# A change to a kernel

A Trainium2 kernel in raw Bass. Each change is traced through the code before it is run; then its result is given, and at the end why.

## The inputs

From the reference program:

~~~python
D_MODEL = 1024
BATCH = 1
SEQ = 512
DEPTH = 2
DEC_BATCH = 1
DEC_SEQ = 512
PAST_LEN = 128
HEAD_DIM = 128
N_MEM = 256
MEM_HEADS = 4
MEM_WIDTH = MEM_HEADS * HEAD_DIM
DIL_GROUPS = ((128, 1), (512, 4), (2048, 16))
DIL_HEADS = 8
DIL_WIDTH = DIL_HEADS * HEAD_DIM
GLA_HEADS = 4
GLA_DK = D_MODEL // 2 // GLA_HEADS
GLA_DV = D_MODEL // GLA_HEADS
GLA_KW = GLA_HEADS * GLA_DK
GLA_VW = GLA_HEADS * GLA_DV
GLA_RANK = 16
GLA_TAU = 16.0
GLA_CHUNK = 64
BRANCH_A = DIL_WIDTH + MEM_WIDTH
BRANCH_B = GLA_VW + MEM_WIDTH
IN_A = 3 * len(DIL_GROUPS) * DIL_WIDTH + MEM_WIDTH + BRANCH_A
IN_B = 2 * GLA_KW + GLA_VW + 2 * GLA_RANK + MEM_WIDTH + BRANCH_B
N_A = (DEPTH + 1) // 2
N_B = DEPTH // 2
EPS = 1e-6
NEG = -1e30
kernel_name = 'hybrid_dilated_gla_memory_encoder'
F32 = jnp.float32
_drawn_inputs = setup_inputs
def setup_inputs(seed: int = 0) -> dict:
    key = jax.random.key(seed)
    ks = jax.random.split(key, 24)
    def w(k, shape, fan_in):
        return jax.random.normal(k, shape, F32) * (fan_in ** -0.5)
    def gain(k, shape):
        return 1.0 + 0.02 * jax.random.normal(k, shape, F32)
    return {
        'x_prompt': jax.random.normal(ks[0], (BATCH, SEQ, D_MODEL), F32),
        'x_sample': jax.random.normal(ks[1], (DEC_BATCH, DEC_SEQ, D_MODEL), F32),
        'mem_prompt': jax.random.normal(ks[2], (BATCH, N_MEM, D_MODEL), F32),
        'mem_sample': jax.random.normal(ks[3], (DEC_BATCH, N_MEM, D_MODEL), F32),
        'a_ln': gain(ks[4], (N_A, D_MODEL)),
        'a_win': w(ks[5], (N_A, D_MODEL, IN_A), D_MODEL),
        'a_mln': gain(ks[6], (N_A, D_MODEL)),
        'a_wmem': w(ks[7], (N_A, D_MODEL, 2 * MEM_WIDTH), D_MODEL),
        'a_wout': w(ks[8], (N_A, BRANCH_A, D_MODEL), BRANCH_A),
        'b_ln': gain(ks[9], (N_B, D_MODEL)),
        'b_win': w(ks[10], (N_B, D_MODEL, IN_B), D_MODEL),
        'b_wg_f': w(ks[11], (N_B, GLA_RANK, GLA_KW), GLA_RANK),
        'b_bg_f': 0.1 * jax.random.normal(ks[12], (N_B, GLA_KW), F32),
        'b_wg_b': w(ks[13], (N_B, GLA_RANK, GLA_KW), GLA_RANK),
        'b_bg_b': 0.1 * jax.random.normal(ks[14], (N_B, GLA_KW), F32),
        'b_onorm': gain(ks[15], (N_B, GLA_DV)),
        'b_mln': gain(ks[16], (N_B, D_MODEL)),
        'b_wmem': w(ks[17], (N_B, D_MODEL, 2 * MEM_WIDTH), D_MODEL),
        'b_wout': w(ks[18], (N_B, BRANCH_B, D_MODEL), BRANCH_B),
        'lnf': gain(ks[19], (D_MODEL,)),
    }
def setup_inputs(seed=0):
    import zlib
    import numpy as np
    out = dict(_drawn_inputs(seed))
    spreads = {}
    factors = {'a_ln': 8.0,
     'a_mln': 8.0,
     'b_ln': 3.149,
     'b_bg_f': 4.2,
     'b_bg_b': 11.96,
     'b_onorm': 55.752,
     'b_mln': 23.995,
     'lnf': 8.049}
    for name, (base, spread) in spreads.items():
        noise = np.random.default_rng([zlib.crc32(name.encode()), seed]).standard_normal(out[name].shape)
        drawn = base * np.exp(spread * noise) if base else spread * noise
        out[name] = __import__('jax').numpy.asarray(drawn.astype(out[name].dtype))
    for name, factor in factors.items():
        out[name] = (out[name] * factor).astype(out[name].dtype)
    return out
~~~

## The kernel

This version passes the check below. Parts that the changes do not touch are left out, as marked.

~~~python
from contextlib import ExitStack
import numpy as np
import concourse.bass as bass
from concourse import mybir
F32 = mybir.dt.float32
F32R = mybir.dt.float32r
U32 = mybir.dt.uint32
ALU = mybir.AluOpType
ACT = mybir.ActivationFunctionType
AX = mybir.AxisListType.X
P = 128
D = 1024
KC = D // P
SEQ = 512
NS = 2
TOK = NS * SEQ
NT = TOK // P
HD = 128
NMEM = 256
MT = NS * NMEM
DIL_HEADS = 8
DIL_W = DIL_HEADS * HD
NG = 3
MEM_HEADS = 4
MEM_W = MEM_HEADS * HD
RES = 4
# ... lines 27 to 29 left out
FC = BRANCH // P
GLA_HEADS = 4
GDV = 256
# ... lines 33 to 55 left out
def need(engine, semaphore, count):
    if not isinstance(count, int) or count > 0:
        engine.wait_ge(semaphore, count)
# ... lines 59 to 64 left out
    act.activation(out, out, ACT.Exp, scale=-0.5).then_inc(root, 1)
# ... lines 66 to 74 left out
def build(nc, A):
    with ExitStack() as top:
        def sb(name, shape, dt=F32, stack=top):
            return stack.enter_context(nc.sbuf_tensor(name, shape, dt))
# ... lines 79 to 88 left out
        z_ps = [ps("z_ps0", 512), ps("z_ps1", 512)]
        s_ps = ps("s_ps", 1024)
        t_ps = ps("t_ps", 1024)
# ... lines 92 to 94 left out
        ones = sb("ones", [P, P])
        gains = sb("gains", [P, 5, KC])
# ... lines 97 to 106 left out
        h_done, hh_done, hl_pool, hl_dve, diag_done, row_done = (
            sem("norm_" + n) for n in ("h_done", "hh_done", "hl_pool", "hl_dve", "diag_done", "row_done"))
        acc_whole = sem("acc_whole")
        x_stored, mt_stored = sem("x_stored"), sem("mt_stored")
        dil_stored = sem("dil_y_stored")
        wv_in = [sem("wv_in0"), sem("wv_in1")]
        k_scratch = scratch("k_scratch", (P, MEM_HEADS, MT))
# ... lines 114 to 119 left out
        def w_view(w, col):
            return w.rearrange("(k p) c -> p k c", p=P)[:, :, bass.ds(col, P)]
        def w_load(sp, w, col, slot, j, nk=KC):
# ... lines 123 to 133 left out
        def unit(pe, j, slot, s, hi, lo, width=SEQ, nk=KC, arrival=None):
# ... lines 135 to 140 left out
            for k in range(nk):
                if arrival is not None:
                    pe.wait_ge(arrival, k + 1)
                pe.matmul(z_ps[s][:, 0:width], w_hi[slot][:, k, :], hi[k][:, tok], start=(k == 0), stop=False)
                pe.matmul(z_ps[s][:, 0:width], w_hi[slot][:, k, :], lo[k][:, tok], start=False, stop=False)
                mm = pe.matmul(z_ps[s][:, 0:width], w_lo[slot][:, k, :], hi[k][:, tok], start=False,
                               stop=(k == nk - 1))
            mm.then_inc(z_ready[s], 1)
        def silu_pair(act, j, outs):
            for s in range(NS):
                act.wait_ge(z_ready[s], j + 1)
                act.activation(outs[s], z_ps[s][:], ACT.Silu).then_inc(z_free[s], 1)
# ... lines 153 to 192 left out
        def op_split_hi(act, j, i, u):
            if i in (0, 5, 6):
                act.wait_ge(raw_in[{0: 2, 5: 3, 6: 4}[i]], 16 * j + 16)
            else:
                act.wait_ge(s_sum, 4 * j + {1: 1, 2: 2, 3: 4, 4: 3}[i])
            need(act, prod, OPS * j + i + 1 - RING)
            act.activation(op_ring(w_hi, u), op_raw[i], ACT.Copy).then_inc(hi_op, 1)
        def op_split_lo(eng, j, i, u):
            eng.wait_ge(hi_op, OPS * j + i + 1)
            eng.tensor_tensor(op_ring(w_lo, u), op_raw[i], op_ring(w_hi, u).bitcast(F32), ALU.subtract).then_inc(lo_op, 1)
        def product(pe, h_hi, h_lo, j, p, i, u, arrival=None):
            out = {0: CHAIN[p], 1: CROSS, 2: CHAIN[p], 3: CROSS, 4: CHAIN[p], 5: SINGLE[p], 6: CHAIN[p]}[i]
            if i == 0 and p in (0, 4):
                need(pe, z_dve, 3 * j)
            if i == 0 and 0 < p < 4:
                need(pe, z_act, 4 * j - 4)
            if i == 1:
                need(pe, z_dve, 3 * j - 2)
            if i in (2, 3, 4):
                pe.wait_ge(z_act, 4 * j + i - 1)
            if i == 5 and p == 0:
                need(pe, z_act, 4 * j)
            if i == 5 and 0 < p < 4:
                need(pe, z_dve, 3 * j)
            if i == 5 and p == 4:
                need(pe, z_act, 4 * j - 4)
            if i == 6:
                pe.wait_ge(z_dve, 3 * j + 2)
            pe.wait_ge(lo_op, OPS * j + i + 1)
            a_hi, a_lo = op_ring(w_hi, u), op_ring(w_lo, u)
            for k in range(4):
                if arrival is not None:
                    arrival(i, k)
                first = k == 0 and i in (0, 1, 5)
                pe.matmul(out, a_hi[:, k, :], h_hi[:, i, k, :], start=first, stop=False, skip_group_check=True)
                pe.matmul(out, a_hi[:, k, :], h_lo[:, i, k, :], start=False, stop=False, skip_group_check=True)
                mm = pe.matmul(out, a_lo[:, k, :], h_hi[:, i, k, :], start=False, stop=(k == 3), skip_group_check=True)
            mm.then_inc(prod, 1)
# ... lines 231 to 233 left out
        def norm_split(tag, xT, acc, gain, hi, lo, first_chunk, st):
            NB, N = 4, NS * KC
            rstd, var, tmp = (sb(f"{tag}_{n}", [P, NT], stack=st) for n in ("rstd", "var", "tmp"))
            diag = sb(f"{tag}_diag", [P, NT, P], stack=st)
# ... lines 238 to 240 left out
            banks = (o_ps, v_ps)
# ... lines 242 to 249 left out
            def low_part(eng, n):
                k, s = n // NS, n % NS
                eng.wait_ge(hh_done, n + 1)
# ... lines 253 to 257 left out
            def _(act):
                root_start(act, rstd[:], var[:], var_done, root, M0)
                split_hi(act, first_chunk, first_chunk // 2, first_chunk % 2)
                for n in range(N):
                    k, s = n // NS, n % NS
                    act.wait_ge(h_done, n + 1)
                    act.activation(hi[:, k, toks[s]], h[n % NB][:], ACT.Copy).then_inc(hh_done, 1)
# ... lines 265 to 267 left out
            def _(pe):
                for t in range(NT):
                    pe.wait_ge(acc_whole, t // 4 + 1)
                    mm = pe.matmul(z_ps[1][:, t:t + 1], acc[0][:, t * P:(t + 1) * P], ones[:, 0:1], start=True,
                                   stop=True)
                mm.then_inc(sum_done, 1)
                for t in range(NT):
                    pe.wait_ge(diag_done, t + 1)
                    pe.matmul(banks[t // 4][:, t % 4 * P:(t % 4 + 1) * P], ones[:], diag[:, t, :], start=True, stop=True)\
                        .then_inc(row_done, 1)
# ... lines 278 to 281 left out
                for n in range(N):
                    k, s = n // NS, n % NS
                    low_part_done(pe, n)
                    pe.matmul(z_ps[s][:], w_hi[slot][:, k, :], hi[:, k, toks[s]], start=(k == 0), stop=False)
                    pe.matmul(z_ps[s][:], w_hi[slot][:, k, :], lo[:, k, toks[s]], start=False, stop=False)
                    mm = pe.matmul(z_ps[s][:], w_lo[slot][:, k, :], hi[:, k, toks[s]], start=False, stop=(k == KC - 1))
                    if k == KC - 1:
                        mm.then_inc(z_ready[s], 1)
            @block.vector
            def _(dve):
# ... lines 292 to 295 left out
                dve.tensor_scalar(var[:], z_ps[1][:, 0:NT], 1.0 / D, EPS, ALU.mult, ALU.add).then_inc(var_done, 1)
                root_refine(dve, rstd[:], var[:], tmp[:], root, step, M0)
                dve.wait_ge(step, 4 * (M0 + 1))
                for t in range(NT):
                    dve.tensor_scalar(diag[:, t, :], ident[:], rstd[:, t:t + 1], None, ALU.mult).then_inc(diag_done, 1)
                split_lo(dve, first_chunk, first_chunk % 2)
                for n in range(N + 2):
                    if n < N:
# ... lines 304 to 306 left out
                        if n < NS:
                            dve.wait_ge(row_done, (s + 1) * NT // NS)
                        out, x, r = h[n % NB][:], xT[:, k, toks[s]], banks[s][:]
                        dve.scalar_tensor_tensor(out=out, in0=x, scalar=gains[:, gain, k:k + 1], in1=r,
                                                 op0=ALU.mult, op1=ALU.mult).then_inc(h_done, 1)
                    if n >= 2 and on_dve(n - 2):
                        low_part(dve, n - 2).then_inc(hl_dve, 1)
                split_lo(dve, first_chunk + 1, (first_chunk + 1) % 2)
            @block.gpsimd
            def _(pool):
                for n in range(N):
                    if not on_dve(n):
                        low_part(pool, n).then_inc(hl_pool, 1)
# ... lines 320 to 330 stand in the diff
            names = [f"row_in{i}" for i in range(NR)] + [f"wk_in{i}" for i in range(MEM_HEADS)] + [
                "turned", "moved0", "moved1", "sq_done", "diag_done", "row_done", "m_row_done", "hs_done", "sums_done", "hh_done",
                "hl_done", "gains_turned", "gains_moved", "mg_done", "kv_done", "kv_moved", "kv_out0", "kv_out1"]
            pro_sems = [nc.alloc_semaphore("pro_" + n) for n in names]
            row_in, wk_in = pro_sems[:NR], pro_sems[NR:NR + MEM_HEADS]
# ... lines 336 to 351 stand in the diff
                eng.wait_ge(hs_done, at + ks)
            def operand_ready(eng, o, b):
                if o in SUMS:
                    eng.wait_ge(sums_done, 2 * SUMS.index(o) + b + 1)
                else:
                    d, s = {0: (0, 0), 3: (1, 1), 5: (1, 0)}[o]
                    scaled_done(eng, d, s, 2 * b + 2)
            @block.sync
            def _(sp):
                def row(t):
                    need(sp, turned, t + 1 - NR)
# ... lines 363 to 382 stand in the diff
                pool.memset(half_col[:], 0.5)
                pool.memset(cell[0][:], 0.0).then_inc(aux_in, 1)
                op_split_lo(pool, 0, 0, 0)
                for n in range(1, 5):
                    weight_sum(pool, 0, n)
                for i in range(1, RING):
                    op_split_lo(pool, 0, i, i)
                for n in range(1, 5):
                    weight_sum(pool, 1, n)
            @block.tensor
            def _(pe):
                def turn(t):
                    pe.wait_ge(row_in[t % NR], 16 * (t // NR) + 16)
                    for b in range(2):
                        need(pe, moved[b], t - 1)
                    dst = (s_ps, t_ps)[t % 2]
                    for k in range(KC):
                        tr = pe.transpose(dst[:, k * P:(k + 1) * P], rows[t % NR][:, k * P:(k + 1) * P], ident[:])
# ... lines 401 to 466 stand in the diff
                    for b in range(2):
# ... lines 468 to 474 stand in the diff
                    if n >= 2:
                        act.wait_ge(kv_out[n % 2], 16 * (n // 2))
                    act.activation(out_row[n % 2], src, ACT.Copy).then_inc(kv_moved, 1)
                    act.wait_ge(kv_moved, n + 1)
# ... lines 479 to 524 stand in the diff
                def row(t):
                    evac(dve, lambda o, i: dve.tensor_copy(o, i), t, 1)
                def variance(g):
                    dve.wait_ge(sq_done, 4 * g + 4)
                    dve.tensor_scalar(var[:, GROUPS[g]], sums[:, GROUPS[g]], 1.0 / D, EPS, ALU.mult, ALU.add).then_inc(var_done, 1)
                def refine(g):
                    c = GROUPS[g]
# ... lines 532 to 538 stand in the diff
                def scale(d, s):
# ... lines 540 to 546 stand in the diff
                        o, i = (a[:, k, :].rearrange("p (r i) -> p r i", r=RES) for a in (o, x))
                        r = banks[s][:].rearrange("p (i r) -> p r i", r=RES)
                        dve.scalar_tensor_tensor(out=o, in0=i, scalar=gains[:, 0, 4 * d + k:4 * d + k + 1], in1=r,
                                                 op0=ALU.mult, op1=ALU.mult).then_inc(hs_done, 1)
                def sums_of(o):
                    for b in range(2):
                        h = slice(2 * b, 2 * b + 2)
                        if o == 1:
                            scaled_done(dve, 0, 1, 2 * b + 2)
                            args = place[1][:, h, :], x12[:, h, :], b11[:, h, :]
# ... lines 557 to 624 stand in the diff
        def outs(qkv, p, c, s, bank, natural):
            tile = qkv[:, PLACE[p][c], s * SEQ:(s + 1) * SEQ]
            if not natural or (p, c) not in ((0, 0), (0, 1), (3, 0)):
                return [(tile, bank)]
            o, b = tile.rearrange("p (i r) -> p i r", r=RES), bank.rearrange("p (r i) -> p i r", r=RES)
            if (p, c) == (0, 0):
                return [(o, b)]
            by = P // 2 // RES
            return [(o[:, 0:by, :], b[:, P - by:P, :]), (o[:, by:P, :], b[:, 0:P - by, :])]
        def evict_act(act, qkv, j, p, i, natural, func=ACT.Copy):
            c, s, bank = {0: (0, 0, CHAIN[p]), 1: (1, 1, CROSS), 2: (0, 1, CHAIN[p]), 6: (1, 0, CHAIN[p])}[i]
            act.wait_ge(prod, OPS * j + i + 1)
            for o, b in outs(qkv, p, c, s, bank, natural):
                part = act.activation(o, b, func)
            part.then_inc(z_act, 1)
        def evict_dve(dve, qkv, j, p, i, natural):
            c, s, bank = {3: (0, 1, CROSS), 4: (1, 1, CHAIN[p]), 5: (0, 0, SINGLE[p])}[i]
            dve.wait_ge(prod, OPS * j + i + 1)
            dve.wait_ge(z_act, 4 * j + {3: 3, 4: 2, 5: 1}[i])
            for o, b in outs(qkv, p, c, s, bank, natural):
                part = dve.tensor_tensor(o, o, b, ALU.add)
            part.then_inc(z_dve, 1)
        def dilated(qkv, work, h_hi, h_lo, y_stored, ended):
            with ExitStack() as st:
                q0, k0 = qkv[:, 0, :], qkv[:, 1, :]
                x = [work[:, s * 8 * 2 * P:(s + 1) * 8 * 2 * P].rearrange("p (t k) -> p t k", t=8) for s in range(NS)]
                v = work[:, 4096:4096 + NG * NT * HD].rearrange("p (g t e) -> p g t e", g=NG, t=NT)
                bias = work[:, 7168:8192].rearrange("p (n k) -> p n k", n=4)
                gate = qkv[:, 2, :]
                mx = sb("mx", [P, 2, 2], stack=st)
                nat = [sb(f"nat{s}", [P, RES, 2], stack=st) for s in range(NS)]
                both = [sb(f"both{s}", [P, 2, RES, 2], stack=st) for s in range(NS)]
                top_, inv = (sb(n, [P, RES], stack=st) for n in ("top", "inv"))
                down, part = (sb(n, [P, 2, RES], stack=st) for n in ("down", "part"))
# ... lines 659 to 669 left out
                TPS = SEQ // P
# ... lines 671 to 677 left out
                def cols(h, p):
                    if h is None:
                        return (QKV_A + p * HD, GATE_A + DIL_W + p * HD)
                    first = [(0, DIL_W), (3 * DIL_W, 4 * DIL_W), (6 * DIL_W, 7 * DIL_W), (2 * DIL_W, 5 * DIL_W),
# ... lines 682 to 684 left out
                def _(sp):
# ... lines 686 to 694 left out
                    sp.dma_start(bias, A["c_bias"]).then_inc(bias_in, 16)
# ... lines 696 to 706 left out
                    for c in range(2):
                        sp.dma_start(w_raw[c][:, 0:KC, :], w_view(A["a_wmem"][0], MEM_W + c * HD)).then_inc(wv_in[c], 16)
                @block.gpsimd
                def _(pool):
# ... lines 711 to 718 left out
                    def factors_out(h, s):
                        pool.wait_ge(fac_done, ordinal(h, s) + 1)
                        pool.dma_start(fac_mem[s].rearrange("(i r) -> i r", r=RES), fac[s][:, 0, :]).then_inc(fac_out, 16)
# ... lines 722 to 724 left out
                    def next_slopes(h):
                        pool.wait_ge(max_done, NT * h + NT)
                        pool.tensor_tensor(bias.rearrange("p r k -> p (r k)"), bias.rearrange("p r k -> p (r k)"),
                                           half_col[:].to_broadcast([P, 8 * P]), ALU.mult).then_inc(bias_ready, 1)
# ... lines 729 to 756 left out
                def _(pe):
# ... lines 758 to 776 left out
                    def turn_probs(h, n):
                        which, half = n // 2, n % 2
# ... lines 779 to 797 left out
                    def weighted_values(h, s):
# ... lines 799 to 808 left out
                        for r in range(TPS):
                            for g in (1, 2):
                                mm = pe.matmul(o_ps[:, r * P:(r + 1) * P], v[:, g, s * TPS + r, :],
# ... lines 812 to 837 left out
                def _(act):
                    def exps(h, n):
                        s, t = 1 - n // TPS, n % TPS
                        act.wait_ge(neg_done, NT * h + n + 1)
                        act.activation(x[s][:, t, :], x[s][:, t, :], ACT.Exp, bias=nat[s][:, t, 0:1],
                                       accum_out=nat[s][:, t, 1:2])
                        act.activation(x[s][:, TPS + t, :], x[s][:, TPS + t, :], ACT.Exp, bias=both[s][:, 1, t, 0:1],
                                       accum_out=both[s][:, 1, t, 1:2]).then_inc(exp_done, 1)
# ... lines 846 to 848 left out
                    def move_probs(h, n):
                        which, half = n // 2, n % 2
# ... lines 851 to 1219 left out
        def memory_b(hi, lo, mix_stored, mix_count, y_stored, spare):
            i, tag = 1, "b"
            with ExitStack() as st:
# ... lines 1223 to 1244 left out
                Q, K, V, G = range(MEM_C)
# ... lines 1246 to 1340 left out
                def _(act):
# ... lines 1342 to 1359 left out
                    def move(h, n):
# ... lines 1361 to 1372 left out
                        if c == Q:
                            out, src = q[:, s * SEQ:(s + 1) * SEQ], z_ps[s][:]
                        else:
                            out, src = (kT if c == K else vT)[:, s * NMEM:(s + 1) * NMEM], z_ps[s][:, 0:NMEM]
# ... lines 1377 to 1414 left out
                def _(dve):
# ... lines 1416 to 1457 left out
                    def memory_rows(b):
                        for k in range(b * KC // 2, (b + 1) * KC // 2):
                            if k % 2 == 0:
                                dve.wait_ge(mh_in[k // 2], 16 if k else 32)
                            need(dve, ml_done, k - 1)
                            dve.scalar_tensor_tensor(out=m_g[k % 2][:], in0=m_hat[:, k, :], scalar=gains[:, 2 * i + 1, k:k + 1],
                                                     in1=m_row[:], op0=ALU.mult, op1=ALU.mult)\
                                .then_inc(mg_done, 1)
                            dve.wait_ge(mh_done, k + 1)
                            dve.tensor_tensor(m_lo[:, k, :], m_g[k % 2][:], m_hi[:, k, :].bitcast(F32), ALU.subtract)\
                                .then_inc(ml_done, 1)
                    def head(h, before, last):
                        for n in range(2 * MEM_C):
# ... lines 1471 to 1478 left out
                            if n == 7:
                                dve.wait_ge(vtr_done, h + 1)
                                need(dve, pv_done, NS * h)
                                dve.tensor_copy(v[:], v_ps[:].rearrange("p (t e) -> p t e", e=HD)).then_inc(v_ready, 1)
# ... lines 1483 to 1499 left out
        def output_projection(i, xT, acc, acc_last, y_a, y_b, st):
# ... lines 1501 to 1509 left out
            sq_done, acc_done = sem(f"{tag}out_sq_done"), sem(f"{tag}out_acc_done")
# ... lines 1511 to 1537 left out
            def _(pool):
# ... lines 1539 to 1543 left out
                def add(c, b):
                    pool.wait_ge(sq_done, c + 1)
# ... lines 1546 to 1565 left out
            def _(pe):
# ... lines 1567 to 1569 left out
                def step(b, f):
                    pe.wait_ge(lo_done, C0 + b + 1)
                    pe.wait_ge(yl, f + 1)
                    for s in range(NS):
# ... lines 1574 to 1576 left out
                        mm = pe.matmul(out, w_lo[(C0 + b) % 2][:, f, :], y_hi[f][:, tok], start=False, stop=(f == FC - 1))
                        if f == FC - 1:
                            mm.then_inc(z_ready[s], 1)
# ... lines 1580 to 1590 left out
            def _(act):
                act.preload_act_table_set("natural_log_exp_and_others")
                for f in range(FC):
# ... lines 1594 to 1596 left out
                    act.activation(y_hi[f], y_raw[f % NB][:], ACT.Copy).then_inc(yh, 1)
                def square(c, b):
# ... lines 1599 to 1605 left out
                    act.activation(out[:], xT[:, c, :] if isinstance(c, int) else xT[:, bass.ds(c, 1), :].rearrange(
                        "p o t -> p (o t)"), ACT.Square).then_inc(sq_done, 1)
# ... lines 1608 to 1619 left out
            def _(dve):
# ... lines 1621 to 1625 left out
                def pair(d2, end, first=False):
                    for n in range(4):
                        if first and n == 2:
                            split_lo(dve, C0 + 2, C0 % 2, nk=FC)
                        b, s = n // 2, n % 2
                        if s == 0 and not first and not (end and b == 1):
# ... lines 1632 to 1636 left out
                        z = first_banks[b][s] if first else z_ps[s][:]
                        if last_stage:
                            dve.tensor_tensor(out, z, res[:, b, s * SEQ:(s + 1) * SEQ], ALU.add).then_inc(z_free[s], 1)
                        else:
                            out, z = out.rearrange("p (i r) -> p i r", r=RES), z.rearrange("p (r i) -> p i r", r=RES)
                            dve.tensor_tensor(out, out, z, ALU.add).then_inc(z_free[s], 1)
                pair(0, False, first=True)
                with dve.Fori(1, PAIRS - 1) as d2:
                    pair(d2, False)
                pair(PAIRS - 1, True)
        mem_stored = [dil_stored, sem("mem_stored1")]
        gla = make_gla(nc, A, locals())
        with ExitStack() as layer:
            qkv = sb("qkv", [P, 8, TOK], stack=layer)
# ... lines 1651 to 1666 stand in the diff
            h_parts = sb("b_parts", [P, 2 * KC, TOK], F32R, stack=layer)
            hi, lo = h_parts[:, 0:KC, :], h_parts[:, KC:2 * KC, :]
            with ExitStack() as inner:
                sb("xb_home", [P, KC, TOK], stack=inner)
                acc = [sb(f"xb_acc{b}", [P, TOK], stack=inner) for b in range(2)]
                with ExitStack() as st:
                    y_b = sb("ay_b", [P, 2 * FC - 2 * KC, TOK], F32R, stack=st)
                    output_projection(0, xb, *acc, h_parts, y_b, st)
# ... lines 1675 to 1680 left out
        with ExitStack() as layer:
# ... lines 1682 to 1687 left out
            final_norm(nc, A, xb, acc, sb, sem, ident, ones, s_ps, t_ps, o_ps, z_ps, acc_whole, sum_done,
                       var_done, root, step)
def final_norm(nc, A, xT, acc, sb, sem, ident, ones, s_ps, t_ps, o_ps, z_ps, acc_whole, sum_done, var_done, root,
               step):
    with ExitStack() as st:
# ... lines 1693 to 1695 left out
        rows = [sb(f"f_rows{i}", [P, D], stack=st) for i in range(3)]
        g_in, g_done, g_moved, turned, moved = (sem("f_" + n) for n in ("g_in", "g_done", "g_moved", "turned", "moved"))
# ... lines 1698 to 1702 left out
        def _(act):
            root_start(act, rstd[:], var[:], var_done, root, M0)
            for b in range(2):
                act.wait_ge(g_done, b + 1)
                act.activation(gain[:, b * 512:(b + 1) * 512], z_ps[b][:], ACT.Copy).then_inc(g_moved, 1)
        @block.tensor
        def _(pe):
            for t in range(NT):
                pe.wait_ge(acc_whole, NS + t // 4 + 1)
                mm = pe.matmul(o_ps[:, t:t + 1], acc[0][:, t * P:(t + 1) * P], ones[:, 0:1], start=True, stop=True)
            mm.then_inc(sum_done, 1)
# ... lines 1714 to 1723 left out
        def _(dve):
# ... lines 1725 to 1728 left out
            dve.tensor_scalar(var[:], o_ps[:, 0:NT], 1.0 / D, EPS, ALU.mult, ALU.add).then_inc(var_done, 1)
# ... lines 1730 to 1732 left out
            for t in range(NT):
                dve.wait_ge(turned, t + 1)
                need(dve, stored[t % 3], 16 * (t // 3))
                dve.scalar_tensor_tensor(out=rows[t % 3][:], in0=turn_ps[t % 2][:], scalar=rstd[:, t:t + 1],
                                         in1=gain[:], op0=ALU.mult, op1=ALU.mult).then_inc(moved, 1)
        @block.sync
        def _(sp):
            sp.dma_start(grow[:], A["lnf"].rearrange("(o d) -> o d", o=1)).then_inc(g_in, 16)
            for t in range(NT):
                out = A["y_prompt" if t < SEQ // P else "y_sample"][0]
                i = t % (SEQ // P)
                sp.wait_ge(moved, t + 1)
                sp.dma_start(out[i * P:(i + 1) * P, :], rows[t % 3][:]).then_inc(stored[t % 3], 16)
            for b in range(3):
                sp.wait_ge(stored[b], 16 * len(range(b, NT, 3)))
def make_gla(nc, A, env):
    sb, sem, unit, w_load = env["sb"], env["sem"], env["unit"], env["w_load"]
    split_hi, split_lo, silu_pair = env["split_hi"], env["split_lo"], env["silu_pair"]
    z_ps, s_ps, t_ps, o_ps, v_ps = env["z_ps"], env["s_ps"], env["t_ps"], env["o_ps"], env["v_ps"]
    z_ready, z_free, ident, ones = env["z_ready"], env["z_free"], env["ident"], env["ones"]
# ... lines 1753 to 1757 left out
    TPS = SEQ // P
    QS = float(GDK) ** -0.5
    Q, K, V, G = 0, 1, 2, 4
    SLOTS = 2 * GLA_C
    FW, BW = 0, 1
    ST = TPS - 1
    def stage(hi, lo, gate, y_stored):
        with ExitStack() as st:
# ... lines 1766 to 1777 left out
            S = buf("S", [P, 2, NS, ST, GDV])
# ... lines 1779 to 1810 left out
            def _(sp):
                sp.dma_start(masks[:], A["c_masks"]).then_inc(c_in, 16)
                sp.dma_start(starts[:], A["c_starts"][:, 0:SEQ]).then_inc(c_in, 16)
# ... lines 1814 to 1830 left out
            def _(pool):
                pool.memset(wg[:], 0.0).then_inc(wg_zero, 1)
                for d, n in enumerate(("b_bg_f", "b_bg_b")):
                    pool.dma_start(bg[:, d, :], A[n][0].rearrange("(h p) -> p h", p=P)).then_inc(bg_in, 16)
# ... lines 1835 to 1839 left out
                def operands(h, n):
# ... lines 1841 to 1845 left out
                    pool.tensor_tensor(E[n % 2][:, 0, :], E[n % 2][:, 0, :], a[:], ALU.mult).then_inc(op_done, 1)
                def squares(h, s):
# ... lines 1848 to 1879 left out
            def _(pe):
                def gates(h):
                    pe.wait_ge(wg_in, 32 * h + 32)
                    need(pe, kd_ready, 2 * h)
                    for d, dst in enumerate((s_ps, t_ps)):
                        for s in range(NS):
                            mm = pe.matmul(dst[:, toks(s)], wg[:, d, :], lrT[:, toks(s)], start=True, stop=True)
                        mm.then_inc(x_done, 1)
                def level(h, i):
# ... lines 1889 to 1902 left out
                    for t in range(NT):
                        tok = slice(t * P, (t + 1) * P)
                        mm = pe.matmul(dst[:, tok], a[:, tok], c[:, tok], start=True, stop=True)
# ... lines 1906 to 1924 left out
                def states(h, r):
# ... lines 1926 to 1932 left out
                    for d in range(2):
                        t = s * TPS + (i if d == FW else TPS - 1 - i)
                        mm = pe.matmul(dst[:, d * GDV:(d + 1) * GDV], kd[:, d, t, :], v[:, t, :], start=True, stop=True)
                    mm.then_inc(st_mm, 1)
                def outputs(h, s):
                    for f, dst in enumerate((o_ps, v_ps)):
# ... lines 1939 to 1944 left out
                        for i in range(TPS):
# ... lines 1946 to 1948 left out
                            mm = pe.matmul(dt, v[:, t, cols], att[:, t, :], start=(i == 0), stop=False,
                                           skip_group_check=True)
                            if i > 0:
                                mm = pe.matmul(dt, S[:, FW, s, i - 1, cols], qi[:, 0, tok], start=False,
# ... lines 1953 to 2311 left out
~~~

## The check

Each version is built for the chip and then run in the instruction-level simulator with its race detector on. The run must end, and the outputs must be finite and agree with the reference within bounds. A version can fail by a data race, a semaphore race, a deadlock, NaN or inf, wrong values, a read of memory that it has not written, or a refusal by the build. The simulator fills memory that was never written with NaN and refuses most reads of bytes that still belong to an earlier tile.

## Change 1, to the kernel above

~~~diff
--- before.py
+++ after.py
@@ -320,11 +320,12 @@
         def prologue(xa, qkv, h_hi, h_lo, early, st):
             NR, NM = 4, MT // P
             N = NT + NM
-            rows, wk = [a[:] for a in early[:NR]], [a[:] for a in early[NR:]]
+            rows, mg, wk = [a[:] for a in early[:NR]], early[NR:NR + 2], [a[:] for a in early[NR + 2:]]
             mt = qkv[:, 4:8, :].rearrange("p a (b i) -> p (a b) i", b=2)
             sums, rstd, var, tmp = (sb(f"an_{n}", [P, N], stack=st) for n in ("sums", "rstd", "var", "tmp"))
             diag = sb("an_diag", [P, NT, P], stack=st)
             out_row = [y[:, b * SEQ:(b + 1) * SEQ] for b in range(2)]
+            squares = qkv[:, 0, :]
             gain_rows = [(A[n] if n == "lnf" else A[n][0]).rearrange("(k p) -> k p", p=P)
                          for n in ("a_ln", "a_mln", "b_ln", "b_mln", "lnf", "b_onorm")]
             NGR = 5 * KC + 2
@@ -336,16 +337,14 @@
             (turned, moved0, moved1, sq_done, diag_done, row_done, m_row_done, hs_done, sums_done, hh_done, hl_done,
              gains_turned, gains_moved, mg_done, kv_done, kv_moved, kv_out0, kv_out1) = pro_sems[NR + MEM_HEADS:]
             moved, kv_out = (moved0, moved1), (kv_out0, kv_out1)
-            srcs = [(A[n][0], i) for n in ("x_prompt", "x_sample") for i in range(SEQ // P)]
-            srcs += [(A[n][0], i) for n in ("mem_prompt", "mem_sample") for i in range(NMEM // P)]
+            srcs = [(A[n][0], i) for n in ("mem_prompt", "mem_sample") for i in range(NMEM // P)]
+            srcs += [(A[n][0], i) for n in ("x_prompt", "x_sample") for i in range(SEQ // P)]
             GROUPS = [slice(0, 4), slice(4, 8), slice(8, 12)]
             banks = (o_ps, v_ps)
             x11, x12, x21, x22 = (xa[:, 4 * d:4 * d + 4, s * SEQ:(s + 1) * SEQ] for d in range(2) for s in range(NS))
             b11 = qkv[:, 2:4, :].rearrange("p a (b i) -> p (a b) i", b=2)
             place = [b11, x11, b11, x22, x12, x21, x21]
             SUMS = [1, 2, 4, 6]
-            HIGH = [0, 5, 1, 2, 3, 4, 6]
-            LOW = [0, 5, 1, 2, 3, 4, 6]
             block = st.enter_context(nc.Block())
             def scaled_done(eng, d, s, ks):
                 at = {(0, 0): 0, (1, 0): 4, (0, 1): 8, (1, 1): 12}[d, s]
@@ -363,20 +362,26 @@
                     need(sp, sq_done, t + 1 - NR)
                     a, i = srcs[t]
                     sp.dma_start(rows[t % NR], a[i * P:(i + 1) * P, :]).then_inc(row_in[t % NR], 16)
+                def key_weights(h):
+                    sp.dma_start(wk[h], w_view(A["a_wmem"][0], h * HD)).then_inc(wk_in[h], 16)
                 sp.dma_start(ident[:], A["c_ident"]).then_inc(ident_in, 16)
-                for t in range(NT):
+                for t in range(NM):
                     row(t)
+                key_weights(0)
+                for t in range(NM, N):
+                    row(t)
+                    if t == NM + 3:
+                        key_weights(1)
                 pair_load(sp, A["a_win"][0], (0, DIL_W), 0)
-                for t in range(NT, N):
-                    row(t)
-                for h in range(MEM_HEADS):
-                    sp.dma_start(wk[h], w_view(A["a_wmem"][0], h * HD)).then_inc(wk_in[h], 16)
+                key_weights(2)
+                key_weights(3)
                 for b in range(2):
-                    sp.wait_ge(moved[b], N)
+                    sp.wait_ge(moved[b], NM)
                 sp.dma_start(mt_scratch, mt).then_inc(mt_stored, 16)
                 pair_load(sp, A["a_win"][0], (3 * DIL_W, 4 * DIL_W), 1)
                 for b in range(2):
                     sp.wait_ge(kv_out[b], 16 * (3 - b))
+                sp.wait_ge(mt_stored, 16)
             @block.gpsimd
             def _(pool):
                 pool.memset(ones[:], 1.0).then_inc(aux_in, 1)
@@ -401,66 +406,78 @@
                     tr.then_inc(turned, 1)
                 def spread(s):
                     for t in range(4):
-                        pe.wait_ge(diag_done, 4 * s + t + 1)
-                        pe.matmul(banks[s][:, t * P:(t + 1) * P], ones[:], diag[:, 4 * s + t, :], start=True, stop=True)\
+                        pe.wait_ge(diag_done, NM + 4 * s + t + 1)
+                        pe.matmul(banks[s][:, t * P:(t + 1) * P], ones[:], diag[:, 4 * (1 - s) + t, :], start=True, stop=True)\
                             .then_inc(row_done, 1)
                 def one(i):
-                    product(pe, h_hi, h_lo, 0, 0, i, i,
-                            arrival=lambda o, k: pe.wait_ge(hl_done, 2 * LOW.index(o) + k // 2 + 1))
-                def keys(h):
-                    pe.wait_ge(wk_in[h], 16)
-                    need(pe, kv_moved, h)
-                    out = (s_ps, t_ps)[h % 2]
-                    for k in range(KC):
+                    product(pe, h_hi, h_lo, 0, 0, i, i, arrival=lambda o, k: pe.wait_ge(hl_done, 2 * o + k // 2 + 1))
+                def keys(h, half):
+                    if half == 0:
+                        pe.wait_ge(wk_in[h], 16)
+                    if half == 0 and h == 0:
+                        pe.wait_ge(gains_moved, 2)
+                    if half == 0 and h == 1:
+                        pe.wait_ge(mg_done, KC)
+                        pe.wait_ge(kv_moved, 1)
+                    if half == 0 and h > 1:
+                        pe.wait_ge(kv_moved, h)
+                    for k in range(4 * half, 4 * half + 4):
                         if h == 0:
                             pe.wait_ge(mg_done, k + 1)
-                        mm = pe.matmul(out[:, 0:MT], wk[h][:, k, :], mt[:, k, :], start=(k == 0), stop=(k == KC - 1))
-                    mm.then_inc(kv_done, 1)
+                        mm = pe.matmul(z_ps[h % 2][:], wk[h][:, k, :], mg[k // 4][:, k % 4, :], start=(k == 0),
+                                       stop=(k == KC - 1))
+                    if half == 1:
+                        mm.then_inc(kv_done, 1)
                 pe.wait_ge(ident_in, 16)
                 pe.wait_ge(aux_in, 1)
-                for t in range(4):
+                for t in range(NM):
                     turn(t)
                 pe.wait_ge(const_in, 16 * 6)
                 pe.transpose(z_ps[0][:, 0:NGR], diag[0:NGR, NT - 1, :], ident[0:NGR, 0:NGR]).then_inc(gains_turned, 1)
-                for t in range(4, 6):
-                    turn(t)
-                spread(0)
+                for m in range(NM):
+                    pe.wait_ge(diag_done, m + 1)
+                    pe.matmul(z_ps[1][:, m * P:(m + 1) * P], ones[:], diag[:, m, :], start=True, stop=True).then_inc(m_row_done, 1)
+                turn(4)
+                turn(5)
+                keys(0, 0)
                 turn(6)
                 turn(7)
+                keys(0, 1)
+                turn(8)
+                spread(0)
+                turn(9)
+                keys(1, 0)
+                turn(10)
+                turn(11)
+                keys(1, 1)
+                keys(2, 0)
                 spread(1)
-                for t in range(NT, N):
-                    turn(t)
-                pe.wait_ge(gains_moved, 2)
+                keys(2, 1)
+                keys(3, 0)
+                keys(3, 1)
+                pe.wait_ge(kv_moved, MEM_HEADS)
                 one(0)
-                for m in range(NM):
-                    pe.wait_ge(diag_done, NT + m + 1)
-                    pe.matmul(z_ps[1][:, m * P:(m + 1) * P], ones[:], diag[:, m, :], start=True, stop=True).then_inc(m_row_done, 1)
                 for b in range(2):
                     pe.wait_ge(moved[b], N)
                 for i in range(1, OPS):
                     one(i)
-                    if i <= MEM_HEADS:
-                        keys(i - 1)
             def evac(eng, copy, t, half):
                 eng.wait_ge(turned, t + 1)
                 src, ks = (s_ps, t_ps)[t % 2][:, half * 512:(half + 1) * 512], slice(4 * half, 4 * half + 4)
-                if t >= NT:
-                    out, src = mt[:, ks, (t - NT) * P:(t - NT + 1) * P], src.rearrange("p (k i) -> p k i", k=4)
+                if t < NM:
+                    out, src = mt[:, ks, t * P:(t + 1) * P], src.rearrange("p (k i) -> p k i", k=4)
                 else:
-                    s, i0 = t // 4, t % 4 * (P // RES)
+                    s, i0 = (t - NM) // 4, (t - NM) % 4 * (P // RES)
                     out = xa[:, ks, s * SEQ:(s + 1) * SEQ].rearrange("p k (r i) -> p k r i", r=RES)[:, :, :, i0:i0 + P // RES]
                     src = src.rearrange("p (k i r) -> p k r i", k=4, r=RES)
                 copy(out, src).then_inc(moved[half], 1)
             @block.scalar
             def _(act):
-                def row(t, both=False):
+                def row(t):
                     act.wait_ge(row_in[t % NR], 16 * (t // NR) + 16)
                     need(act, sq_done, t)
-                    act.activation(y[:], rows[t % NR], ACT.Square, accum_out=sums[:, t:t + 1]).then_inc(sq_done, 1)
+                    act.activation(squares, rows[t % NR], ACT.Square, accum_out=sums[:, t:t + 1]).then_inc(sq_done, 1)
                     evac(act, lambda o, i: act.activation(o, i, ACT.Copy), t, 0)
-                    if both:
-                        act.wait_ge(moved[1], t)
-                        evac(act, lambda o, i: act.activation(o, i, ACT.Copy), t, 1)
                 def start(g):
                     root_start(act, rstd[:, GROUPS[g]], var[:, GROUPS[g]], var_done, root, g)
                 def high(o):
@@ -468,7 +485,7 @@
                         operand_ready(act, o, b)
                         if o == 4:
                             act.wait_ge(turned, N)
-                        if o == 6:
+                        if o in (5, 6):
                             act.wait_ge(kv_done, MEM_HEADS)
                         act.activation(h_hi[:, o, 2 * b:2 * b + 2, :], place[o][:, 2 * b:2 * b + 2, :], ACT.Copy).then_inc(hh_done, 1)
                 def out(n, src, dst):
@@ -479,46 +496,47 @@
                     act.dma_start(dst, out_row[n % 2]).then_inc(kv_out[n % 2], 16)
                 def keys_out(h):
                     act.wait_ge(kv_done, h + 1)
-                    out(h + 1, (s_ps, t_ps)[h % 2][:, 0:MT], k_scratch[:, h, :])
+                    out(h + 1, z_ps[h % 2][:], k_scratch[:, h, :])
                 for i, g in enumerate(gain_rows):
                     act.dma_start(diag[i * KC:i * KC + g.shape[0], NT - 1, :], g).then_inc(const_in, 16)
                 act.preload_act_table_set("natural_log_exp_and_others")
-                for t in range(5):
+                for t in range(NM):
                     row(t)
                 start(0)
-                for t in range(5, NT):
-                    row(t)
-                start(1)
-                high(0)
-                row(NT, True)
-                op_split_hi(act, 0, 0, 0)
-                row(NT + 1, True)
-                high(5)
-                row(NT + 2, True)
-                op_split_hi(act, 0, 1, 1)
-                row(NT + 3, True)
-                start(2)
-                high(1)
-                op_split_hi(act, 0, 2, 2)
-                evict_act(act, qkv, 0, 0, 0, True)
-                op_split_hi(act, 0, 3, 3)
+                row(4)
                 act.wait_ge(m_row_done, NM)
                 out(0, z_ps[1][:], m_row_scratch)
+                row(5)
+                row(6)
+                row(7)
+                start(1)
+                row(8)
+                row(9)
+                keys_out(0)
+                row(10)
+                row(11)
+                start(2)
+                high(0)
+                op_split_hi(act, 0, 0, 0)
+                high(1)
+                op_split_hi(act, 0, 1, 1)
+                keys_out(1)
+                op_split_hi(act, 0, 2, 2)
                 high(2)
+                op_split_hi(act, 0, 3, 3)
+                high(3)
                 op_split_hi(act, 0, 4, 4)
+                high(4)
+                keys_out(2)
+                keys_out(3)
+                high(5)
+                evict_act(act, qkv, 0, 0, 0, True)
+                op_split_hi(act, 0, 5, 5)
+                high(6)
                 evict_act(act, qkv, 0, 0, 1, True)
-                high(3)
-                keys_out(0)
-                op_split_hi(act, 0, 5, 5)
+                op_split_hi(act, 0, 6, 6)
                 evict_act(act, qkv, 0, 0, 2, True)
-                high(4)
-                keys_out(1)
-                op_split_hi(act, 0, 6, 6)
-                keys_out(2)
-                op_split_hi(act, 1, 0, 7)
-                keys_out(3)
-                high(6)
-                for i in range(1, 4):
+                for i in range(4):
                     op_split_hi(act, 1, i, 7 + i)
             @block.vector
             def _(dve):
@@ -532,7 +550,7 @@
                     root_refine(dve, rstd[:, c], var[:, c], tmp[:, c], root, step, g)
                     dve.wait_ge(step, 4 * g + 4)
                     if g == 2:
-                        dve.wait_ge(row_done, 4)
+                        dve.wait_ge(m_row_done, NM)
                     for t in range(4):
                         dve.tensor_scalar(diag[:, 4 * (g % 2) + t, :], ident[:], rstd[:, 4 * g + t:4 * g + t + 1], None, ALU.mult)\
                             .then_inc(diag_done, 1)
@@ -540,7 +558,7 @@
                     dve.wait_ge(row_done, 4 * s + 4)
                     if d == 0:
                         for b in range(2):
-                            dve.wait_ge(moved[b], 4 * s + 4)
+                            dve.wait_ge(moved[b], NM + 4 * s + 4)
                     x = (x11, x12, x21, x22)[2 * d + s]
                     for k in range(4):
                         o = b11 if (d, s) == (0, 0) else x
@@ -557,68 +575,76 @@
                         if o == 2:
                             scaled_done(dve, 1, 1, 2 * b + 2)
                             dve.wait_ge(sums_done, b + 1)
-                            dve.wait_ge(hl_done, 2 * LOW.index(0) + b + 1)
+                            dve.wait_ge(hl_done, b + 1)
                             args = place[2][:, h, :], x22[:, h, :], place[1][:, h, :]
                         if o == 4:
                             dve.wait_ge(hs_done, 12 + 2 * b + 2)
                             args = place[4][:, h, :], x22[:, h, :], x12[:, h, :]
                         if o == 6:
                             dve.wait_ge(sums_done, 2 + b + 1)
-                            dve.wait_ge(hl_done, 2 * LOW.index(5) + b + 1)
+                            dve.wait_ge(hl_done, 2 * 5 + b + 1)
                             args = place[6][:, h, :], x21[:, h, :], place[2][:, h, :]
                         dve.tensor_tensor(*args, ALU.subtract).then_inc(sums_done, 1)
-                def lows(o, parts=(0, 1)):
-                    for b in parts:
-                        dve.wait_ge(hh_done, 2 * HIGH.index(o) + b + 1)
+                def lows(o):
+                    for b in range(2):
+                        dve.wait_ge(hh_done, 2 * o + b + 1)
                         h = slice(2 * b, 2 * b + 2)
                         dve.tensor_tensor(h_lo[:, o, h, :], place[o][:, h, :], h_hi[:, o, h, :].bitcast(F32), ALU.subtract)\
                             .then_inc(hl_done, 1)
-                def memory_rows():
+                def memory_rows(ks):
                     dve.wait_ge(kv_moved, 1)
-                    dve.wait_ge(mt_stored, 16)
-                    for k in range(KC):
-                        dve.scalar_tensor_tensor(out=mt[:, k, :], in0=mt[:, k, :], scalar=gains[:, 1, k:k + 1], in1=z_ps[1][:],
-                                                 op0=ALU.mult, op1=ALU.mult).then_inc(mg_done, 1)
+                    for b in range(2):
+                        dve.wait_ge(moved[b], NM)
+                    for k in ks:
+                        dve.scalar_tensor_tensor(out=mg[k // 4][:, k % 4, :], in0=mt[:, k, :], scalar=gains[:, 1, k:k + 1],
+                                                 in1=z_ps[1][:], op0=ALU.mult, op1=ALU.mult).then_inc(mg_done, 1)
                 dve.memset(eps_col[:], EPS).then_inc(eps_set, 1)
-                for t in range(4):
+                for t in range(NM):
                     row(t)
-                variance(0)
-                row(4)
-                refine(0)
-                row(5)
-                row(6)
                 dve.wait_ge(gains_turned, 1)
                 dve.tensor_copy(gains[:].rearrange("p a k -> p (a k)"), z_ps[0][:, 0:5 * KC]).then_inc(gains_moved, 1)
                 dve.tensor_copy(onorm[:], z_ps[0][:, 5 * KC:NGR]).then_inc(gains_moved, 1)
                 dve.wait_ge(gains_moved, 2)
-                scale(0, 0)
+                variance(0)
+                refine(0)
+                row(4)
+                row(5)
+                memory_rows(range(0, 4))
+                row(6)
+                memory_rows(range(4, KC))
                 row(7)
                 variance(1)
+                row(8)
+                refine(1)
+                row(9)
+                scale(0, 0)
+                row(10)
+                row(11)
+                variance(2)
                 scale(1, 0)
-                refine(1)
+                refine(2)
                 lows(0)
                 scale(0, 1)
                 sums_of(1)
-                lows(5)
-                variance(2)
+                lows(1)
                 scale(1, 1)
-                refine(2)
-                lows(1)
                 sums_of(2)
                 lows(2)
-                memory_rows()
                 lows(3)
                 sums_of(4)
                 lows(4)
+                lows(5)
                 sums_of(6)
-                evict_dve(dve, qkv, 0, 0, 3, True)
+                lows(6)
                 dve.wait_ge(lo_op, RING)
                 op_split_lo(dve, 0, 5, 5)
+                evict_dve(dve, qkv, 0, 0, 3, True)
+                op_split_lo(dve, 0, 6, 6)
                 evict_dve(dve, qkv, 0, 0, 4, True)
-                op_split_lo(dve, 0, 6, 6)
-                lows(6)
+                for i in range(2):
+                    op_split_lo(dve, 1, i, 7 + i)
                 evict_dve(dve, qkv, 0, 0, 5, True)
-                for i in range(4):
+                for i in range(2, 4):
                     op_split_lo(dve, 1, i, 7 + i)
             return pro_sems
         PLACE = [(0, 1), (2, 3), (4, 5), (6, 7), (6, 2)]
@@ -1651,16 +1677,16 @@
             y_stored = dil_stored
             work = sb("work", [P, KC * TOK], stack=layer)
             with ExitStack() as st:
-                rows, wk = [], []
+                rows, mg, wk = [], [], []
                 with ExitStack() as first:
                     for t in range(2):
                         sb(f"ah_four{t}", [P, 4, 4, SEQ], stack=first)
                         rows += [sb(f"rows{2 * t + b}", [P, D], stack=first) for b in range(2)]
-                        sb(f"ah_sixth{t}", [P, 4, SEQ], stack=first)
+                        mg.append(sb(f"mg{t}", [P, 4, SEQ], stack=first))
                         wk += [sb(f"wk{2 * t + b}", [P, KC, P], stack=first) for b in range(2)]
                 h_hi, h_lo = (sb(n, [P, OPS, 4, SEQ], F32R, stack=st) for n in ("ah_hi", "ah_lo"))
                 with ExitStack() as inner:
-                    pro_sems = prologue(work[:].rearrange("p (k t) -> p k t", k=KC), qkv, h_hi, h_lo, rows + wk, inner)
+                    pro_sems = prologue(work[:].rearrange("p (k t) -> p k t", k=KC), qkv, h_hi, h_lo, rows + mg + wk, inner)
                 dil_sems = dilated(qkv, work, h_hi, h_lo, y_stored, pro_sems)
             xb = memory_a(qkv, work, y_stored, 16 * DIL_HEADS, y_stored, dil_sems + strassen_sems)
         with ExitStack() as layer:
~~~

### Trace

1. The diff, hunk by hunk.
   - Header: `early` gains two `mg` tiles, `squares = qkv[:, 0, :]` is added, and HIGH/LOW go.
   - Sources: the four memory tiles come first (t=0..3), then eight x tiles (4..11).
   - SP: rows 0..11, `wk` 0..3 interleaved, `moved` waits of NM, and an `mt_stored` wait at the end.
   - PE: `spread` uses `diag[4*(1-s)+t]`. `keys` is split in halves, writes `z_ps[h % 2]` and reads `mg`. m_row goes into `z_ps[1]` early. All keys precede `one(0)`.
   - evac, Act and DVE: t<NM selects `mt`. Act loses `both`. The lists are reordered, `high(5)` also waits `kv_done`, and `memory_rows` takes ranges and writes `mg`.
   - Allocation: the `ah_sixth` placeholders become `mg`.

2. Overlay. `h_hi` has seven 8 KiB operands. `four` covers 0-3, two 4 KiB rows cover 4, `mg0` covers 5 and `wk0,1` cover 6; `h_lo` likewise covers rows 2,3, `mg1` and `wk2,3`. Could `high(5)` overwrite `mg0` while keys read it? `if o in (5, 6): act.wait_ge(kv_done, MEM_HEADS)` needs all four heads finished. `lows(5)` follows `hh_done` 11, so `mg1` is covered too. `high(4)` waits turned 12, and the squares that read rows ended before `start(2)`. Closed.

3. Shapes. `mg[k // 4][:, k % 4, :]` is [128,512]. k=0 goes to mg0 row 0, k=4 to mg1 row 0 and k=7 to mg1 row 3. `z_ps` is 512 fp32, one 2 KiB bank, and SBUF fp32 operands feed the PE. `squares` is [128,1024] against a [128,1024] row.

4. Does `squares` collide with the first eviction into `qkv[:, 0]`? Square t waits `sq_done >= t`. The last increment (12) gates `variance(2)`, whose `var_done` gates `start(2)` on Act, ahead of every eviction. `b11` is qkv 2:4 and `mt` 4:8, so neither shares bytes with it.

5. Group and diag indices. g=0 (memory) fills diag 0..3, `diag_done` 1..4. g=1 fills 4..7, counts 5..8. g=2 fills 0..3, counts 9..12. `spread(0)` waits 5..8 and reads 4..7; `spread(1)` waits 9..12 and reads 0..3. Reuse of 0..3 is gated by `m_row_done` 4. diag 7 held the gain rows; DVE waited `gains_turned` before `refine(1)`. The indices agree.

6. Bank z_ps[0]: gains, then keys 0 and 2. keys(0) waits `gains_moved` 2. keys(2) waits `kv_moved` 2, which is `out(1)` from `keys_out(0)`.
   Bank z_ps[1]: m_row, then keys 1 and 3. keys(1) waits `mg_done` 8 and `kv_moved` 1, so both readers are finished. keys(3) waits `kv_moved` 3. Act and DVE do not read m_row together, as `memory_rows` waits `kv_moved` 1. The PSUM_COLLISION case that the Trainium skill's PSUM page describes (two engines on one bank and quadrant) is excluded.

7. PE order, early part. m_row matmuls need `diag_done` 4. DVE `refine(0)` follows rows 0..3 and needs `start(0)`, which Act issues after row(3). Then turn(4) (moved 3) and turn(5) (moved 4). keys(0,0) needs `mg_done` 4; DVE reaches it after row(5), given `kv_moved` 1 from Act after row(4), which needs turned 5. No cycle.
   turn(6) and turn(7) need moved 5 and 6. keys(0,1) needs `mg_done` 8, after DVE row(6). turn(8) needs moved 7. `spread(0)` needs `refine(1)`, after row(8), turned 9, already issued. turn(10) and turn(11) need moved 9 and 10, rows 8 and 9 on both engines. Act `keys_out(0)` after row(9) needs `kv_done` 1, which is met.

8. PE order, late part. keys(2,0) needs `kv_moved` 2. `spread(1)` needs `refine(2)`, after `start(2)` and row(11). keys(3,0) needs `keys_out(1)`, which follows `high(1)` on Act; that needs `sums_of(1)`, after `scale(0,1)`, after `spread(1)`. All precede it. `kv_moved` 4 needs `keys_out(2)` after `high(4)`; DVE reaches `sums_of(4)` without any product. Staging: n=2 waits kv_out0 16, n=3 kv_out1 16, n=4 kv_out0 32. SP's end waits are 48 and 32, matching three and two stores.

9. Products. `high(5)` needs `kv_done` 4, already reached. `sums_of(6)` waits `hl_done` 11 and 12, given by `lows(5)` just before it. `one(2)` needs z_act 1; `one(3)` needs z_act 2, after `high(6)`, which needs `sums_of(6)`. `one(4)` needs z_act 3. `one(5)` needs lo_op 6, issued by DVE ahead of eviction 3. `one(6)` needs z_dve 2 and lo_op 7: evictions 3 and 4 and split 6 precede it. RING is left out; pool splits `range(1, RING)` and DVE starts at 5, so it is 5. Splits (1,0..3) need prod 3,4,5,6, all reachable. DVE does split (1,1) before eviction 5, and that split needs only prod 4. No loop.

10. Counts. `high` and `lows` both run 0,1,...,6, so `2 * o + b + 1` fits `hh_done` and `hl_done`. `SUMS` is 1,2,4,6 and matches the DVE order. `hs_done` order is (0,0),(1,0),(0,1),(1,1), as `at` says.

11. `lows(1)` now precedes `scale(1,1)`, which reads v_ps; before, it came after. Could `one(1)` write v_ps first, if CROSS is there? CROSS is defined in omitted lines. Whatever it is, PE waits `kv_moved` 4 before `one(0)`. Act gives that after `high(4)`, which waits sums of operand 4, issued by DVE after `scale(1,1)`; both of its halves wait `hs_done` 14 and 16. Closed for any choice.

12. `keys_out(3)` may still read z_ps[1] during `one(0)`..`one(4)`. Could CHAIN[0] or CROSS be that bank? The old code wrote m_row there right after `one(0)` and left it unread while `one(1)` ran, which that passing version could not do if either were z_ps[1]. SINGLE[0] is used by `one(5)`, which needs `lows(5)`, after `high(5)`, after `kv_moved` 5. If CHAIN[0] is z_ps[0], `kv_moved` 4 covers head 2.

13. Removed `mt_stored` wait on DVE: `mt` is no longer overwritten in place, and evictions here write qkv 0 and 1. SP's `sp.wait_ge(mt_stored, 16)` holds the block end until the store lands. `mt` reads wait `moved[b]` NM on both halves. `b11` is overwritten in `sums_of(2)` after `hl_done` b+1. `moved[1]` now has only DVE increments.

14. Forecast. No fault follows from the printed lines. The riskiest new access is the product bank write against late readers of v_ps and z_ps; `pe.wait_ge(kv_moved, MEM_HEADS)` before `one(0)` closes it. The residue is the unseen bodies of `pair_load` and `weight_sum` and the bank constants. The version is expected to pass.

Verdict before the run: it passes the check (chance of passing: 85 in 100).

### Result

The version passed the check.

## Why change 1 passed

A near version failed with a data race:

~~~text
PsumBankConflict: PSUM bank conflict (core 0): DVE READ(z_ps1) and the earlier Activation READ(z_ps1) both use PSUM bank 1, partitions 0-31, and nothing orders them: the earlier instruction is Activation instruction #21 and engine DVE is only synchronized with Activation instructions through #16.
Prior Instruction I-522 : ACT Activation wait:S[pro_m_row_done]>=4 out=[dt.float32@y_set:[[1024, 128], [1, 512]]] in=[dt.float32@z_ps1_set:[[512, 128], [1, 512]], 0, 1, 0] func=ActivationFunctionType.Copy  update:S[pro_kv_moved]++1
[cut]
~~~

From that version to this one:

~~~diff
--- before.py
+++ after.py
@@ -505,7 +505,7 @@
                 start(0)
                 row(4)
-                row(5)
                 act.wait_ge(m_row_done, NM)
                 out(0, z_ps[1][:], m_row_scratch)
+                row(5)
                 row(6)
                 row(7)
@@ -593,5 +593,5 @@
                             .then_inc(hl_done, 1)
                 def memory_rows(ks):
-                    dve.wait_ge(m_row_done, NM)
+                    dve.wait_ge(kv_moved, 1)
                     for b in range(2):
                         dve.wait_ge(moved[b], NM)
~~~

The place that could most easily break is bank `z_ps[1]` after the m_row matmuls. Two engines want it: Activation copies it out in `out(0, z_ps[1][:], m_row_scratch)`, and DVE reads it as `in1=z_ps[1][:]` in `memory_rows`. Both are reads, but the Trainium skill's PSUM page says that ScalarE and VectorE reading one bank and quadrant together also collide.

The line that keeps it right is `dve.wait_ge(kv_moved, 1)`. That count comes only from the completed copy in `out(0, ...)`, so DVE starts after Activation has left the bank. The near version waited `m_row_done`, which only shows that the PE has written the row. Its message names this pair: DVE READ(z_ps1) against the earlier Activation read waiting `S[pro_m_row_done]>=4`, with nothing ordering them. Moving `row(5)` behind `out` orders nothing between those two reads. With the new wait alone, no cycle would arise in the printed order, since `turn(5)` precedes `keys(0, 0)` (not run).

Later writers of the bank are held too: `keys(1, 0)` waits `mg_done` KC and `kv_moved` 1, and `keys(3, 0)` waits `kv_moved` 3. The deciding rule is in the message and on the PSUM page; the order is in the code.

On a chip. No chip run of this version is shown, and a pass in the simulator leaves that open.

The trace in hindsight. The forecast was right. Step 6 decided it: "Act and DVE do not read m_row together, as `memory_rows` waits `kv_moved` 1".

Step 12 is false in "may still read z_ps[1] during `one(0)`..`one(4)`". `one(2)` waits z_act 1, whose eviction follows `keys_out(3)` and its wait for `kv_moved` 5, so only `one(0)` and `one(1)` can overlap that read.

Steps 11 and 12 worked around the omitted bank constants, step 12 by inference from the old passing order. Step 9 took RING as 5, with its definition left out. The pass settles those doubts for the simulator only. Step 14 called the product banks the riskiest access; the near run shows that the m_row reads were also fragile. Its claim that `pe.wait_ge(kv_moved, MEM_HEADS)` closes that access is too strong: count 4 comes from `keys_out(2)`, so the wait does not cover the read of z_ps[1] in `keys_out(3)`, which rests on the bank inference of step 12.

To carry over. When a change moves a PSUM row so that two engines read it, check that the second reader waits for the first reader's completion, not merely the writer's: read against read on one bank and quadrant is a conflict.
